# A change to a kernel

A Trainium2 kernel in raw Bass. Each change is traced through the code before it is run; then its result is given, and at the end why.

## The inputs

From the reference program:

~~~python
D_MODEL = 2048
BATCH = 1
SEQ = 256
DEPTH = 2
MIX_WIDTH = 2048
CONV_WIDTH = 1024
CONV_KERNEL = 31
MOBA_HEADS = 8
MOBA_HEAD_DIM = 128
MOBA_WIDTH = MOBA_HEADS * MOBA_HEAD_DIM
MOBA_BLOCK = 256
MOBA_TOPK = 3
MOBA_QCHUNK = 32
EVEN_IN = 3 * CONV_WIDTH + 4 * MOBA_WIDTH
DSA_HEADS = 16
DSA_HEAD_DIM = 128
DSA_WIDTH = DSA_HEADS * DSA_HEAD_DIM
Q_LORA = 512
KV_LORA = 256
IDX_HEADS = 16
IDX_DIM = 64
DSA_TOPK_MAX = 256
DSA_QCHUNK = 128
ODD_IN = Q_LORA + KV_LORA + IDX_DIM + IDX_HEADS + DSA_WIDTH
N_EVEN = (DEPTH + 1) // 2
N_ODD = DEPTH // 2
EPS = 1e-6
DEPTH_2 = 1
CHUNK = 64
GDN_HEAD_DIM = 128
GDN_WIDTH = D_MODEL // 2
GDN_HEADS = GDN_WIDTH // GDN_HEAD_DIM
SC_WIDTH = D_MODEL - GDN_WIDTH
GDN_CONV = 4
SC_CONV = 3
FFN_CONV = 3
N_MEM = 256
XATTN_HEADS = 4
XATTN_HEAD_DIM = D_MODEL // XATTN_HEADS
D_FF = ((8 * D_MODEL // 3 + 255) // 256) * 256
N_MIX_IN = 4 * GDN_WIDTH + 2 * GDN_HEADS + 3 * SC_WIDTH
_drawn_inputs = setup_inputs
def setup_inputs(seed=0):
    out = dict(first_inputs(seed))
    for name, value in second_inputs(seed + 1).items():
        if name != "x":
            out[name + "_2"] = value
    return out
def setup_inputs(seed=0):
    import zlib
    import numpy as np
    out = dict(_drawn_inputs(seed))
    spreads = {}
    factors = {'even_norm': 7.387,
     'even_b_glu': 8.0,
     'even_b_dw': 5.939,
     'even_conv_ln_g': 8.0,
     'even_conv_ln_b': 8.0,
     'even_b_pw': 6.928,
     'odd_norm': 4.069,
     'odd_q_norm': 5.566,
     'odd_kv_norm': 8.0,
     'odd_ik_ln_g': 5.506,
     'odd_ik_ln_b': 6.53,
     'mix_norm_2': 3.703,
     'gdn_out_norm_2': 34.821,
     'xattn_norm_2': 8.0,
     'mem_norm_2': 8.0,
     'ffn_norm_2': 21.149,
     'final_norm_2': 7.853}
    for name, (base, spread) in spreads.items():
        noise = np.random.default_rng([zlib.crc32(name.encode()), seed]).standard_normal(out[name].shape)
        drawn = base * np.exp(spread * noise) if base else spread * noise
        out[name] = jnp.asarray(drawn.astype(out[name].dtype))
    for name, factor in factors.items():
        out[name] = (out[name] * factor).astype(out[name].dtype)
    return out
~~~

## The kernel

This version passes the check below. Parts that the changes do not touch are left out, as marked.

~~~python
from contextlib import ExitStack, contextmanager
import numpy as np
import concourse.bass as bass
from concourse import mybir
F32 = mybir.dt.float32
F32R = mybir.dt.float32r
ACT = mybir.ActivationFunctionType
ALU = mybir.AluOpType
AX_X = mybir.AxisListType.X
P = 128
T = 256
TT = T // P
D = 2048
KT = D // P
EPS = 1e-6
NEG = -1.0e30
CW = 1024
CT = CW // P
TAPS = 31
HEADS = 8
MOBA_SCALE = DSA_SCALE = 128 ** -0.5
TAKEN = -3.0e38
DSA_HEADS = 16
Q_LORA, KV_LORA = 512, 256
QT, CKT = Q_LORA // P, KV_LORA // P
IDX_HEADS, IDX_DIM = 16, 64
DSA_TOPK = T // 4
GH = 8
CHUNK = 64
N_MEM = 256
XH = 4
X_SCALE = (D // XH) ** -0.5
XT = D // XH // P
D_FF = 5632
FT = D_FF // P
# ... lines 36 to 42 stand in the diff
RING = 2
LAG = 3
ACC = 2
STG = 4
PAD = 4
class Seg:
    def __init__(self, name, units, kt, staged=False, wide=False):
        self.name, self.units, self.kt, self.staged, self.wide = name, units, kt, staged, wide
        self.gated = name in ("e_gt", "e_gt1", "e_agate", "o_gate0", "o_gate1", "g_z")
        self.paired = staged or self.gated or name in ("e_k", "e_q", "o_iq", "o_q", "g_c", "x_q", "x_k")
        self.kq = kt // 4
        self.k0 = 8 if name in ("e_out", "g_out") else 0
        self.per_chunk = 2 if wide else max(2, 2 * KT // kt)
def segments():
    s = [Seg("e_gt", 4, 16), Seg("e_val", 4, 16, True), Seg("e_gt1", 4, 16), Seg("e_val1", 4, 16, True), Seg("e_k", 8, 16),
         Seg("e_q", 8, 16), Seg("e_v", 8, 16, wide=True), Seg("e_bgate", 8, 16),
         Seg("e_agate", 8, 16), Seg("e_pw", 8, 8, True), Seg("e_out", 16, 16, wide=True),
         Seg("o_small", 7, 16), Seg("o_gate0", 8, 16), Seg("o_iq", 8, 4),
         Seg("o_gate1", 8, 16), Seg("o_q", 16, 4), Seg("o_out", 16, 16, wide=True),
         Seg("g_qkv", 24, 16, True), Seg("g_ab", 1, 16), Seg("g_z", 8, 16),
         Seg("g_c", 8, 16), Seg("g_h", 8, 16, True), Seg("g_b", 8, 16, True),
         Seg("g_out", 16, 16, wide=True),
         Seg("x_k", 16, 16), Seg("x_v", 16, 16, wide=True), Seg("x_q", 16, 16), Seg("x_out", 16, 16, wide=True)]
    for p, (_, tiles) in enumerate(FFN_PARTS):
        s += [Seg(f"f_up{p}", 2 * tiles, 16, True), Seg(f"f_down{p}", 16, tiles, wide=True)]
    n = c = f = w = paired = gated = 0
    st = STG
    for g in s:
        g.n0, g.s0, g.c0, g.d0, g.f0, g.w0 = n, st, c, paired, f, w
        g.chunks = (g.units + g.per_chunk - 1) // g.per_chunk
        n += g.units
        c += g.chunks
        g.g0 = gated
        gated += g.units if g.gated else 0
        paired += g.units if g.paired else 0
        st += g.units if g.staged else 0
        f += 0 if g.wide else g.units
        w += g.units // 4 if g.wide else 0
    return {g.name: g for g in s}
class Chain:
    def __init__(self, eng, sem):
        self.eng, self.sem, self.n, self.reg = eng, sem, 0, None
    def count(self):
        return self.n if self.reg is None else self.n + self.reg
    def link(self, ins):
        self.n += 1
        ins.then_inc(self.sem, 1)
        self.eng.wait_ge(self.sem, self.count())
    @contextmanager
    def loop(self, first, end, step):
        n0 = self.n
        with self.eng.Fori(first, end) as i:
            self.reg = (i - first) * step if step else None
            yield i
        assert self.n - n0 == step, f"the loop's body has {self.n - n0} links, not {step}"
        self.reg = None
        self.n = n0 + step * (end - first)
def param_rows(a):
    def row(x):
        return x.rearrange("a (m p) -> (a m) p", p=P)
    tables = [[("even_norm", row(a["even_norm"])), ("b_glu", row(a["even_b_glu"])), ("b_dw", row(a["even_b_dw"])),
               ("cln_g", row(a["even_conv_ln_g"])), ("cln_b", row(a["even_conv_ln_b"])), ("b_pw", row(a["even_b_pw"])),
               ("odd_norm", row(a["odd_norm"])), ("q_norm", row(a["odd_q_norm"])), ("kv_norm", row(a["odd_kv_norm"])),
               ("mix_norm", row(a["mix_norm_2"])), ("x_norm", row(a["xattn_norm_2"])), ("gdn_out", a["gdn_out_norm_2"])],
              [("mem_norm", row(a["mem_norm_2"])), ("ffn_norm", row(a["ffn_norm_2"])),
               ("sc_conv", a["sc_conv_2"].rearrange("a j (m p) -> (a j m) p", p=P)),
               ("ik_g", a["odd_ik_ln_g"]), ("ik_b", a["odd_ik_ln_b"])],
# ... lines 110 to 168 left out
def build(nc, a, out):
    S = segments()
# ... lines 171 to 180 left out
    KB = 1024
# ... lines 182 to 211 left out
    SCR = at[0]
    at[0] += 8 * KB + 256
    AR = at[0]
# ... lines 215 to 227 left out
    pe_pt = place("pe_pt", [P, 2, TT, T], off=SCR + 4 * KB)
    p_third = place("p_third", [P, TT, T], off=XSQ)
    small = place("small", [P, 3, 8], off=SCR + 8 * KB)
    gate = place("gate", [P, DSA_HEADS, T], off=AR)
# ... lines 232 to 309 left out
    def p_slot(a_):
        return (a_ - A_ODD) % 3 if A_ODD <= a_ < A_X else a_ % 2
# ... lines 312 to 317 left out
    ps = [nc.alloc_psum_tensor(f"ps{i}", [P, 512], F32) for i in range(8)]
    acc = ps[0:ACC]
    names = ["params_loaded", "tables_loaded", "tables_turned", "x_loaded00", "x_loaded01", "x_loaded10", "x_loaded11", "gain_loaded", "first_loaded", "first_hi", "first_lo", "consts_ready", "rows_turned", "params_ready",
# ... lines 321 to 325 left out
             "o_ready", "o_drained", "out_scaled_dve", "out_scaled_act", "stored",
# ... lines 327 to 331 left out
    sem = {n: nc.alloc_semaphore(n) for n in names}
# ... lines 333 to 343 left out
    H_GROUPS = {"conv": 0, "qe": 2, "ya": 4, "cq": 6, "cq_again": 7, "gate": 8, "gdn": 12, "xattn": 16}
# ... lines 345 to 350 left out
    def gate_tile(k):
# ... lines 352 to 364 left out
    def gated_tile(g, jj):
        to, first = {"e_gt": (sig, 0), "e_gt1": (sig, 4), "e_bgate": (bg, 0), "e_agate": (ag, 0), "o_gate0": (gate, 0), "o_gate1": (gate, 8),
# ... lines 367 to 370 left out
    def chunk_src(g, c, k):
        cols2 = g.per_chunk * P
        w1, w2 = a["even_w_in"][0], a["w_mix_in_2"][0]
        start = {"e_gt": (w1, CW), "e_val": (w1, 0), "e_gt1": (w1, CW + 4 * P), "e_val1": (w1, 4 * P),
# ... lines 375 to 379 left out
                 "o_iq": (a["odd_w_iq"][0], 0), "o_q": (a["odd_w_qb"][0], 0), "o_out": (a["odd_w_out"][0], 0),
# ... lines 381 to 397 left out
    def wide_src(g, i, b):
        where = {"e_v": (a["even_w_in"][0], 5 * CW, 0), "e_out": (a["even_w_out"][0], 0, 0), "o_out": (a["odd_w_out"][0], 0, 0),
# ... lines 400 to 470 left out
    def _(pool):
# ... lines 472 to 499 left out
        pool.wait_ge(sem["o_drained"], A_ODD + DSA_HEADS)
# ... lines 501 to 522 left out
        pool.wait_ge(sem["h_ready"], H_GROUPS["gdn"] + 4)
# ... lines 524 to 544 left out
    def pair(g, c):
        if g.name == "o_out" and c == 0:
# ... lines 547 to 571 left out
    def _(pe):
# ... lines 573 to 625 left out
        def wide_unit(g, j, cat, tiles_ready, act0, parts=range(TT), tile=None):
            n, c, q = g.n0 + j, j // 4, j % 4
            slot, group = n % WHL, g.w0 + c
            pe.wait_ge(sem["lo_ready"], n + 1)
            for t in parts:
                o, toks = pair(g, c)[t], slice(t * P, (t + 1) * P)
                if q == 0 and group >= 2:
                    pe.wait_ge(sem["emptied"], 2 * (group - 2) + t + 1)
                for kk in range(g.kq):
                    step = q * g.kq + kk
                    k = (step + g.k0) % g.kt
                    if c == 0 and t == 0:
                        if tiles_ready is not None and step % 4 == 0:
                            pe.wait_ge(sem["h_ready"], tiles_ready + step // 4 + 1)
                        if act0 is not None and k % 2 == 0:
                            pe.wait_ge(sem["act_ready"], act0 + k // 2 + 1)
                    first, end = step == 0, step == g.kt - 1
                    hi, lo = quarter(whi[slot], g, kk), quarter(wlo[slot], g, kk)
                    rows_of = cat[:, k] if tile is None else tile(k)
                    mm(o[:], rows_of[:, 0, toks], hi, start=first, stop=False)
                    mm(o[:], rows_of[:, 0, toks], lo, start=False, stop=False)
                    ins = mm(o[:], rows_of[:, 1, toks], hi, start=False, stop=end)
                if q == 3 and t == 0:
                    ins.then_inc(sem["row_ready"], 1)
            if t == TT - 1:
                ins.then_inc(sem["acc_ready"], 1)
        def wide_seg(name, cat=None, tiles_ready=None, act0=None, first=0, norm=None, rows_apart=False, tile=None):
            g = S[name]
            if rows_apart:
                for j in range(first, g.units - 4):
                    wide_unit(g, j, h_cat if cat is None else cat, tiles_ready, act0, tile=tile)
                for t in range(TT):
                    for j in range(g.units - 4, g.units):
                        wide_unit(g, j, h_cat if cat is None else cat, tiles_ready, act0, (t,), tile=tile)
                return
            for j in range(first, g.units):
                wide_unit(g, j, h_cat if cat is None else cat, tiles_ready, act0, tile=tile)
# ... lines 663 to 730 left out
        def e_values(h, a_):
            o = ps[6 + a_ % 2]
            mm(o[:, 0:T], ve[:, 0, h * P:(h + 1) * P], pe_pt[:, a_ % 2, 0, :], start=True, stop=False)
            return mm(o[:, P:T], ve[:, 1, h * P:(h + 1) * P], pe_pt[:, a_ % 2, 1, 0:P], start=False, stop=True)
# ... lines 735 to 743 left out
        def e_heads_beside(u0):
            def also(j):
# ... lines 746 to 755 left out
                if 4 <= u_ < 4 + HEADS:
# ... lines 757 to 760 left out
                    e_values(h, h).then_inc(sem["o_ready"], 1)
# ... lines 762 to 765 left out
                if u_ == 12:
                    pe.wait_ge(sem["conv_total"], 2)
                    pe.wait_ge(sem["masked"], HEADS)
                    mm(ps[3][:, 0:T], ones[:], xsq[:], start=True, stop=True).then_inc(sem["conv_var"], 1)
            return also
        seg("e_bgate", also=e_heads_beside(0))
        seg("e_agate", also=e_heads_beside(8), read="agate_read")
        seg("e_pw", tiles_ready=H_GROUPS["conv"])
        wide_seg("e_out", tiles_ready=H_GROUPS["qe"], rows_apart=True)
        turn_first(1)
        seg("o_small", norm=1)
        def key_beside(j):
            if j == 0:
                pe.wait_ge(sem["cq_sq"], 1)
                for t in range(QT):
                    mm(ps[2][:, 0:T], ones[:], osq[:, t, :], start=(t == 0), stop=(t == QT - 1))
                for t in range(CKT):
                    mm(ps[3][:, 0:T], ones[:], osq[:, QT + t, :], start=(t == 0), stop=(t == CKT - 1))
                mm(ps[4][:, 0:T], ones[0:IDX_DIM, :], ik[0:IDX_DIM, :], start=True, stop=True).then_inc(sem["cq_stat"], 1)
            if j == 2:
                pe.wait_ge(sem["ik_sq"], 1)
                mm(ps[5][:, 0:T], ones[0:IDX_DIM, :], ikt[0:IDX_DIM, :], start=True, stop=True).then_inc(sem["ik_var"], 1)
            if j == 4:
                for kt in range(TT):
                    ins = nc.tensor.transpose(ps[7][:, T + kt * IDX_HEADS:T + (kt + 1) * IDX_HEADS],
                                              iw[IW, kt * P:(kt + 1) * P], ident[IW, IW])
                ins.then_inc(sem["iw_turned"], 1)
        def index_beside(j):
            if j == 0:
                pe.wait_ge(*emptied(S["o_iq"], 8))
                pe.wait_ge(sem["iw_ready"], 1)
                pe.wait_ge(sem["ik_copied"], 16)
            for p in ((0, 1), (2,), (3, 4), (5,), (6, 7), (), (), ())[j]:
                two = (2 * p, 2 * p + 1)
                if p >= 3:
                    pe.wait_ge(sem["relu_ready"], two[1] - 5)
                for qt in range(TT):
                    for h in two:
                        r = slice(IDX_DIM * (h % 2), IDX_DIM * (h % 2) + IDX_DIM)
                        keys, c = (qt + 1) * P, qt * P
                        ins = mm(ps[2 + h % 6][:, c:c + keys], iq[r, p, qt * P:(qt + 1) * P], ik[r, 0:keys],
                                 start=True, stop=True)
                        if qt == TT - 1:
                            ins.then_inc(sem["idx_ready"], 1)
        seg("o_gate0", also=key_beside)
        seg("o_iq", H_GROUPS["cq"], rhs=cq_cat)
        seg("o_gate1", also=index_beside, read="tiles_read")
        def uk_turn(h):
            pe.wait_ge(ukv_loaded[h % UKV], 32 * (h // UKV + 1))
            if h >= 1:
                pe.wait_ge(sem["ukt_ready"], h)
            for ct in range(CKT):
                cols = slice(ct * P, (ct + 1) * P)
                ins = nc.tensor.transpose(ps[5][:, cols], ukv[:, h % UKV, 0, cols], ident[:])
            ins.then_inc(sem["uk_turned"], 1)
        def values_keys(h):
            pe.wait_ge(sem["ukt_ready"], h + 1)
            if h >= 2:
                pe.wait_ge(sem["vk_drained"], h - 1)
            o = ps[6 + h % 2]
            for kt in range(TT):
                keys = slice(kt * P, (kt + 1) * P)
                for ct in range(CKT):
                    mm(o[:, keys], ckv[:, ct, keys], ukv[:, h % UKV, 1, ct * P:(ct + 1) * P],
                       start=(ct == 0), stop=(ct == CKT - 1))
            for ct in range(CKT):
                ins = mm(o[:, T:2 * T], ukt[:, h % 2, ct * P:(ct + 1) * P], ckv[:, ct, :],
# ... lines 833 to 845 stand in the diff
            pe.wait_ge(*emptied(S["o_q"], h + 1))
            pe.wait_ge(sem["vk_drained"], h + 1)
            pe.wait_ge(sem["masked"], a_ - 1)
            for qt in range(TT):
                ins = mm(ps[2 + a_ % 2][:, span(qt)], qo[:, h, qt * P:(qt + 1) * P], vk_tile(h)[:, 1, 0:(qt + 1) * P],
                         start=True, stop=True)
            ins.then_inc(sem["scores_ready"], 1)
        def dsa_turn(h):
            a_ = A_ODD + h
            pe.wait_ge(sem["p_ready"], a_ + 1)
            pe.wait_ge(sem["pt_ready"], a_)
            for kt in range(TT):
                for qt in range(kt, TT):
                    ins = nc.tensor.transpose(ps[4][:, (kt + qt) * P:(kt + qt + 1) * P],
                                              p_half(a_, qt)[:, kt * P:(kt + 1) * P], ident[:])
            ins.then_inc(sem["pt_turned"], 1)
        def dsa_values(h):
            a_ = A_ODD + h
            pe.wait_ge(sem["pt_ready"], a_ + 1)
            if h == 0:
                pe.wait_ge(*emptied(S["o_q"], 16))
            pe.wait_ge(sem["o_drained"], a_ - 1)
            o, v = O_BANKS[h % 2], vk_tile(h)[:, 0]
            mm(o[:, 0:T], v[:, 0:P], pe_pt[:, a_ % 2, 0, :], start=True, stop=False)
            mm(o[:, P:T], v[:, P:T], pe_pt[:, a_ % 2, 1, 0:P], start=False, stop=True).then_inc(sem["o_ready"], 1)
        for s in range(DSA_HEADS + 3):
            if s < DSA_HEADS:
                dsa_scores(s)
            if 2 <= s < DSA_HEADS + 2:
                dsa_turn(s - 2)
            if s >= 3:
                dsa_values(s - 3)
            if s + V_AHEAD < DSA_HEADS:
# ... lines 879 to 887 stand in the diff
        seg("g_qkv", norm=2)
        tr = nc.tensor.transpose
        rows_ = [slice(b * CHUNK, (b + 1) * CHUNK) for b in range(P // CHUNK)]
        first, second = rows_
        def four(o, lhs, rhs):
            for i in range(4):
                ins = mm(o[:, i * P:(i + 1) * P], lhs(i), rhs(i), start=True, stop=True)
            return ins
        def chunks4(o, lhs, rhs, half=0):
            for i in range(4):
                for r in rows_:
                    c = (4 * half + i) * CHUNK
                    ins = mm(o[r, c:c + CHUNK], lhs(i, r), rhs(i, r), start=True, stop=True)
            return ins
        def turn4(o, src):
            for i in range(4):
                ins = tr(o[:, i * P:(i + 1) * P], src(i), ident[:])
            return ins
        def tile(t, hh, name):
            return lambda i: gt[2 * t + hh][name][:, i, :]
        def small(t, hh, name):
            return lambda i, r: gt[2 * t + hh][name][r, i, :]
        def eye(i, r):
            return ident[r, r]
        def ab_turn():
            pe.wait_ge(*emptied(S["g_ab"], 1))
            for t in range(TT):
                ins = tr(ps[2][:, 2 * GH * t:2 * GH * (t + 1)], ab[0:2 * GH, t * P:(t + 1) * P], ident[0:2 * GH, 0:2 * GH])
            return ins
        def cumsum():
            pe.wait_ge(sem["masks_ready"], 1)
            after(pe, "log_decay")
            lg = sm["lg"]
            for t in range(TT):
                r = lg[:, t * GH:(t + 1) * GH]
                mm(ps[3][:, t * GH:(t + 1) * GH], mat["triu"][:], r, start=True, stop=True)
                ins = mm(ps[3][:, 16 + t * GH:16 + (t + 1) * GH], ones[:], r, start=True, stop=True)
            return ins
        def l2_sum(s):
            after(pe, "l2_square", s)
            return mm(ps[4][:], ones[:], l2[:].rearrange("p a t -> p (a t)"), start=True, stop=True)
        def log_rows(t, hh):
            after(pe, "l2_scale", 7)
            if t:
                after(pe, "attn", 0, 1)
                if hh:
                    pe.wait_ge(sem["posted"], S["g_b"].s0 + 8)
            one = lambda name: lambda i: sm[name][:, t * GH + 4 * hh + i:t * GH + 4 * hh + i + 1].to_broadcast([P, P])
            four(bank_x(t, hh), one("lg"), lambda i: mat["triu"][:])
            return four(bank_y(t, hh), one("beta"), lambda i: ident[:])
        def qk(which, t, hh):
            return lambda i: qkv[:, which * GH + 4 * hh + i, t * P:(t + 1) * P]
        def gram(t, hh):
            after(pe, "beta_decay" if t else "log_diff", t, hh)
            four(bank_x(t, hh), qk(1, t, hh), qk(1, t, hh))
            return four(query_bank(t, hh), qk(1, t, hh), qk(0, t, hh))
        def a_turn(t, hh):
            after(pe, "a_t", t, hh)
            return chunks4(bank_x(t, hh), lambda i, r: gt[2 * t + hh]["AT"][r, i, r], eye)
        def pow2(t, hh):
            after(pe, "attn" if t else "low", t, hh)
            chunks4(bank_y(t, hh), small(t, hh, "LT"), small(t, hh, "L"), 0)
            return chunks4(bank_y(t, hh), small(t, hh, "L"), small(t, hh, "LT"), 1)
        def pow4(t, hh):
            after(pe, "pow2_c", t, hh)
            after(pe, "aoff", t, hh)
# ... lines 954 to 1056 left out
        for name, key in steps.of("pe", 14):
            if (name, key) == ("o_turn", (1,)):
                after(pe, "o_gate", 0)
                wide_unit(S["g_out"], 0, h_cat, H_GROUPS["gdn"], None)
            go(name, *key)
        wide_seg("g_out", tiles_ready=H_GROUPS["gdn"], first=1, norm=4)
# ... lines 1063 to 1072 left out
        def x_values(h, a_):
            for d in range(XT):
                o = ps[6 + d // 2][:, (d % 2) * T:(d % 2 + 1) * T]
                c = (XT * h + d) * P
                for kt in range(TT):
                    ins = mm(o, xv[:, kt, c:c + P], pe_pt[:, a_ % 2, kt, :], start=(kt == 0), stop=(kt == 1))
# ... lines 1079 to 1097 left out
        def head_values(h):
# ... lines 1099 to 1101 left out
            x_values(h, a_).then_inc(sem["o_ready"], 1)
# ... lines 1103 to 1115 left out
        wide_unit(x_out, 0, h_cat, H_GROUPS["xattn"], None)
        head_scores(3)
        wide_unit(x_out, 1, h_cat, H_GROUPS["xattn"], None)
        head_turn(3)
        head_values(3)
        wide_seg("x_out", tiles_ready=H_GROUPS["xattn"], first=2, rows_apart=True)
# ... lines 1122 to 1126 left out
    def _(act):
# ... lines 1128 to 1206 left out
        def split_to(n1):
            for n in range(st["split"], n1):
                g, j = seg_of_unit[n]
                split(g, j, n)
            st["split"] = max(st["split"], n1)
        def drain_to(n1):
            for n in range(st["drained"], n1):
                drain(seg_of_unit[n][0], n)
            st["drained"] = max(st["drained"], n1)
# ... lines 1216 to 1219 left out
        def seg(name, late=None, unrolled=False, tail=None):
            g = S[name]
            straight = g.units % 4 != 0 or g.name == "o_small" or unrolled or g.per_chunk > 2 or g.gated
            for j in range(g.units if straight else 4):
                split_to(g.n0 + j + 1)
                drain_to(g.n0 + j + 1 - LAG)
# ... lines 1226 to 1239 left out
        def section(name, ahead=WHL):
            drain_to(S[name].n0)
# ... lines 1242 to 1265 left out
        def wide_seg(name, beside):
            g = S[name]
            for j in range(g.units):
                split_to(g.n0 + j + 1)
                drain_to(g.n0 + j + 1 - LAG)
# ... lines 1271 to 1298 left out
        def halved_norm(k, roots, halves, g, then):
            drain_to(S[then].n0)
# ... lines 1301 to 1360 left out
        def pt_step(a_, pt, src, used, h):
            act.wait_ge(sem["pt_turned"], a_ + 1)
            if h >= 2:
                act.wait_ge(used, h - 1)
            cols = 2 * T if a_ >= A_X else P + T
            af(flat(pt[:, a_ % 2])[:, 0:cols], src[:, 0:cols], ACT.Copy).then_inc(sem["pt_ready"], 1)
        def e_heads_beside(u0):
            def also(i, b):
                u_ = u0 + 4 * i + b
                if 6 <= u_ < 6 + HEADS:
                    h = u_ - 6
                    pt_step(h, pe_pt, ps[4 + h % 2], sem["o_ready"], h)
# ... lines 1373 to 1378 left out
                if u_ == 14:
                    act.wait_ge(sem["conv_centred"], 1)
                    act.wait_ge(sem["o_ready"], HEADS)
# ... lines 1382 to 1390 left out
        drain_to(agate.n0 + 6)
# ... lines 1392 to 1394 left out
        drain_to(agate.n0 + 7)
        functions_to("e_agate", 6)
        def conv_round(q):
            act.wait_ge(sem["agate_read"], q + 1)
            h_round(H_GROUPS["conv"] + q, 1, lambda _: conv[:, 4 * q:4 * q + 4],
                    lambda _: act.wait_ge(sem["conv_silu"], 4 * q + 4), 4 * q)
        def qe_round(q):
            if q == 0:
                act.wait_ge(sem["acc_ready"], agate.n0 + 8)
                act.wait_ge(sem["o_drained"], HEADS)
            h_round(H_GROUPS["qe"] + q, 1, lambda _: qe[:, 4 * q:4 * q + 4], lambda _: None, CT + 4 * q)
        def ya_round(q):
            if q == 0:
                act.wait_ge(sem["acc_ready"], pw.n0 + 8)
            h_round(H_GROUPS["ya"] + q, 1, lambda _: ya[:, 4 * q:4 * q + 4],
                    lambda _: act.wait_ge(sem["posted"], pw.s0 + 4 * q + 4), 4 * q)
        split_to(pw.n0 + 2)
        conv_round(0)
        split_to(pw.n0 + 3)
        conv_round(1)
        section("e_pw")
        functions_to("e_agate", 8)
        seg("e_pw", lambda i, b: qe_round(4 * i + b - 1) if 4 * i + b in (1, 2) else None)
        for j in range(3):
            split_to(e_out.n0 + j + 1)
            drain_to(pw.n0 + 6 + j)
        ya_round(0)
        ya_round(1)
        wide_seg("e_out", lambda c: squares(S["e_out"], c))
        halved_norm(1, 2, 1, S["e_out"], "o_small")
        seg("o_small")
        split_to(S["o_gate0"].n0 + 2)
        drain_to(S["o_gate0"].n0)
        af(osq[:, 0:QT], cq[:], ACT.Square)
        act.wait_ge(*emptied(S["o_small"], S["o_small"].units))
        af(osq[:, QT:QT + CKT], ckv[:], ACT.Square).then_inc(sem["cq_sq"], 1)
        def key_beside(i, b):
            if 4 * i + b == 2:
                act.wait_ge(sem["cq_stat"], 1)
                af(orq[:, 0, :], ps[2][:, 0:T], ACT.Sqrt, bias=eps[:], scale=1.0 / Q_LORA)
                af(orq[:, 1, :], ps[3][:, 0:T], ACT.Sqrt, bias=eps[:], scale=1.0 / KV_LORA).then_inc(sem["cq_std"], 1)
            if 4 * i + b == 4:
                act.wait_ge(sem["ik_var"], 1)
                af(rstd[IK], ps[5][IK, 0:T], ACT.Sqrt, bias=eps[IK], scale=1.0 / IDX_DIM).then_inc(sem["ik_std"], 1)
            if 4 * i + b == 5:
                act.wait_ge(sem["cq_normed"], 1)
                af(cq_hi[:], cq[:], ACT.Copy).then_inc(sem["hhi_ready"], 1)
        def relu_step(h):
            act.wait_ge(sem["idx_ready"], h + 1)
            if h >= 2:
                act.wait_ge(sem["idx_added"], h - 1)
            af(relu[:, h % 2], ps[2 + h % 6][:, 0:P + T], ACT.Relu).then_inc(sem["relu_ready"], 1)
        def index_beside(i, b):
            j = 4 * i + b
            for h in INDEX_AT[j]:
                relu_step(h)
        seg("o_gate0", key_beside)
        seg("o_iq", tail="o_gate0")
        seg("o_gate1", index_beside)
        split_to(S["o_q"].n0 + 2)
        drain_to(S["o_q"].n0 - 2)
        split_to(S["o_q"].n0 + 3)
        act.wait_ge(sem["tiles_read"], 1)
        h_round(H_GROUPS["cq_again"], 1, lambda q: cq[:], lambda q: None)
        drain_to(S["o_q"].n0)
        functions_to("o_gate1", 6)
        def vk_copy(h):
            act.wait_ge(sem["vk_ready"], h + 1)
            if h >= VKS:
                act.wait_ge(sem["o_ready"], A_ODD + h - VKS + 1)
            af(flat(vk_tile(h)), ps[6 + h % 2][:], ACT.Copy).then_inc(sem["vk_drained"], 1)
        def ukt_copy(h):
            act.wait_ge(sem["uk_turned"], h + 1)
            if h >= 2:
                act.wait_ge(sem["vk_ready"], h - 1)
# ... lines 1470 to 1481 stand in the diff
        def gate_round(q):
            act.wait_ge(sem["o_drained"], A_ODD + 4 * q + 4)
            if q == 1:
                act.wait_ge(sem["vk_ready"], DSA_HEADS)
            if q % 2 == 0:
                act.wait_ge(sem["scores_ready"], A_ODD + 4 * q + 8)
# ... lines 1488 to 1497 stand in the diff
                ukt_copy(s + V_AHEAD + 1)
            if s in (1, 3, 5, 7):
# ... lines 1500 to 1509 stand in the diff
            gained_squares(c)
        wide_seg("o_out", mix_squares)
        drain_to(S["g_qkv"].n0)
        table_for_roots()
        square_row(S["o_out"], 0)
        act.wait_ge(sem["gained"], 7)
        square(x[:, 0, 3 * WIDE:], 1, 0, 3)
        root_of(0, "half_totalled", 2, "half_std")
        root_of(0, "half_totalled", 3, "half_std", 1)
        split_to(S["g_qkv"].n0 + 3)
        square_row(S["o_out"], 1)
        act.wait_ge(sem["gained"], 8)
        square(last_row, 1, 1, 3)
        root_of(1, "totalled", 3, "std_ready")
        root_of(1, "totalled", 4, "std_ready", 1)
        halved_rows(2, 4, S["o_out"], [row_of(x, c) for c in range(3)] + [last_row])
        def silu_behind(i, b):
            if b == 3 and not (isinstance(i, int) and i == 0):
                late_silu(i - 1)
        seg("g_qkv", silu_behind)
        ach = Chain(act, sem["act_chain"])
        t3 = lambda name, n=TT: sm[name][:].rearrange("p (t h) -> p t h", t=n)
        flat4 = lambda t: t[:].rearrange("p a t -> p (a t)")
        def ab_exp():
            act.wait_ge(sem["gdn_loaded"], 32)
            after(act, "ab_copy")
            af(t3("beta"), t3("abt")[:, :, 0:GH], ACT.Sigmoid)
            ach.link(af(sm["sp"][:], sm["at"][:], ACT.Abs))
            ach.link(af(sm["sp"][:], sm["sp"][:], ACT.Exp, scale=-1.0))
            af(sm["alog"][:], sm["alog"][:], ACT.Exp)
            return af(sm["sp"][:], sm["sp"][:], ACT.Ln, bias=1.0)
        def cum_exp():
            after(act, "cumsum")
            af(sm["gcum"][:], ps[3][:, 0:16], ACT.Copy)
            return af(sm["eg"][:], ps[3][:, 0:16], ACT.Exp)
        def to_last_exp():
            after(act, "to_last")
            return af(sm["dl"][:], sm["dl"][:], ACT.Exp)
        def l2_square(s):
            if s >= 1:
                after(act, "l2_scale", s - 1)
            else:
                act.wait_ge(sem["qkv_silu"], 6)
                after(act, "ab_turn")
            return af(l2[:], qkv[:, 2 * s:2 * s + 2, :], ACT.Square)
        def l2_root(s):
            after(act, "l2_sum", s)
            return af(l2[:].rearrange("p a t -> p (a t)"), ps[4][:], ACT.Sqrt, bias=eps[:])
        def decay_q(t, hh):
            after(act, "log_rows", t, hh)
            return af(flat4(gt[2 * t + hh]["eg"]), bank_x(t, hh)[:], ACT.Exp)
        def decay(t, hh):
            after(act, "log_diff", t, hh)
            return af(gt[2 * t + hh]["dT"][:], gt[2 * t + hh]["dT"][:], ACT.Exp)
        def copier(step, bank_, name):
            def go(t, hh):
                after(act, step, t, hh)
                return af(flat4(gt[2 * t + hh][name]), bank_(t, hh)[:], ACT.Copy)
            return go
        def small_copier(step, name):
            def go(t, hh):
                after(act, step, t, hh)
                return af(flat4(gt[2 * t + hh][name]), bank_x(t, hh)[:, 0:4 * CHUNK], ACT.Copy)
            return go
        heads = lambda v: v.rearrange("p (h c) -> p h c", h=4)
        rows_ = [slice(b * CHUNK, (b + 1) * CHUNK) for b in range(P // CHUNK)]
# ... lines 1576 to 1634 left out
        drain_to(S["g_b"].n0 + 8)
# ... lines 1636 to 1675 left out
        for j in range(x_v.units):
            split_to(x_v.n0 + j + 1)
            drain_to(x_v.n0 + j + 1 - LAG)
# ... lines 1679 to 1690 left out
        def heads_beside(v):
            for h in range(XH - 1):
                if v == XT * h + 8:
                    exp_step(A_X + h)
                if v == XT * h + 9:
                    pt_step(A_X + h, pe_pt, ps[4 + h % 2], sem["o_ready"], A_X + h)
        for j in range(16):
            split_to(S["x_q"].n0 + j + 1)
            drain_to(S["x_q"].n0 + j + 1 - LAG)
# ... lines 1700 to 1707 left out
        for q in range(3):
            split_to(S["x_out"].n0 + q + 1)
            drain_to(S["x_q"].n0 + 14 + q)
# ... lines 1711 to 1717 left out
        pt_step(A_X + 3, pe_pt, ps[5], sem["o_ready"], A_X + 3)
# ... lines 1719 to 1721 left out
        for p in range(3):
# ... lines 1723 to 1734 left out
            for j in range(down.units):
                split_to(down.n0 + j + 1)
                drain_to(down.n0 + j + 1 - LAG)
# ... lines 1738 to 1756 left out
    def _(dve):
# ... lines 1758 to 1831 left out
        def split_to(n1):
            for n in range(st["split"], n1):
                g, j = seg_of_unit[n]
                split(g, j, n)
            st["split"] = max(st["split"], n1)
# ... lines 1837 to 2013 left out
        def mask_step(a_, bias, scale, bank_=None):
            dve.wait_ge(sem["scores_ready"], a_ + 1)
            if a_ >= 2:
                dve.wait_ge(sem["pt_turned"], a_ - 2 if A_ODD <= a_ < A_X else a_ - 1)
# ... lines 2018 to 2036 left out
        def e_heads_beside(u0):
            taps = conv_taps(220, 7)
            def also(i, b):
# ... lines 2040 to 2048 left out
                if 7 <= u_ < 7 + HEADS:
                    h = u_ - 7
                    dve.wait_ge(sem["o_ready"], h + 1)
# ... lines 2052 to 2074 left out
        h_rest(H_GROUPS["conv"], 0, conv[:, 0:4])
        split_to(pw.n0 + 3)
        h_rest(H_GROUPS["conv"], 1, conv[:, 4:8])
        section("e_pw")
        seg("e_pw", lambda i, b: h_rest(H_GROUPS["qe"], 4 * i + b - 1, qe[:, 16 * i + 4 * b - 4:16 * i + 4 * b], CT)
# ... lines 2080 to 2083 left out
        for q in range(2):
            h_rest(H_GROUPS["ya"], q, ya[:, 4 * q:4 * q + 4])
# ... lines 2086 to 2088 left out
        def key_beside(i, b):
# ... lines 2090 to 2112 left out
            if 4 * i + b == 6:
                dve.wait_ge(sem["hhi_ready"], H_GROUPS["cq"] + 1)
# ... lines 2115 to 2118 left out
                    .then_inc(sem["iw_ready"], 1)
        def index_add(h):
            dve.wait_ge(sem["relu_ready"], h + 1)
            if h:
                dve.wait_ge(sem["idx_added"], h)
            for qt in range(TT):
                w = iwt[:, qt, h:h + 1]
                total_, score = isum[:, span(qt)], relu[:, h % 2, span(qt)]
                if h == 0:
                    ins = nc.vector.tensor_scalar(total_, score, w, None, ALU.mult)
                else:
                    ins = stt(total_, score, w, total_, ALU.mult, ALU.add)
            ins.then_inc(sem["idx_added"], 1)
        def index_beside(i, b):
            j = 4 * i + b
            for h in INDEX_AT[j]:
                index_add(h)
            if j == 7:
                dve.wait_ge(sem["idx_added"], IDX_HEADS)
                ch.link(tt(iwork[:], isum[:], causal[:], ALU.add))
                top_k(3)
        rounds = [0]
        def top_k(n1):
            for r in range(rounds[0], n1):
                qt = r % 2
                ch.link(nc.vector.max(top8[:, qt, :], iwork[:, span(qt)]))
                ch.link(nc.vector.match_replace(out=iwork[:, span(qt)], in_to_replace=top8[:, qt, :],
                                                in_values=iwork[:, span(qt)], imm_value=TAKEN))
            rounds[0] = max(rounds[0], n1)
        seg("o_gate0", key_beside, unrolled=True)
        seg("o_iq")
        seg("o_gate1", index_beside, unrolled=True, sums_first=True)
        split_to(S["o_q"].n0 + 2)
        post_to(S["o_q"].n0 - 2)
        top_k(5)
        post_to(S["o_q"].n0 - 1)
        split_to(S["o_q"].n0 + 3)
        dve.wait_ge(sem["hhi_ready"], H_GROUPS["cq_again"] + 1)
        tt(h_lo[:, 0:QT], cq[:], h_hi[:, 0:QT].bitcast(F32), ALU.subtract).then_inc(sem["h_ready"], 1)
        post_to(S["o_q"].n0)
        def choose(i, b):
            j = 4 * i + b
            if 3 <= j < 14:
                top_k(min(j + 3, 2 * DSA_TOPK // 8))
            if j == 14:
                ch.link(nc.vector.tensor_scalar(iwork[:], iwork[:], 0.5 * TAKEN, NEG, ALU.is_gt, ALU.mult))
                tt(dbias[:], iwork[:], causal[:], ALU.add).then_inc(sem["top_ready"], 1)
        seg("o_q", choose, unrolled=True)
        post_to(S["o_out"].n0)
        def gate_rest(q):
            dve.wait_ge(sem["hhi_ready"], H_GROUPS["gate"] + q + 1)
            cat, first = gate_group(q)
            hi_, lo_ = cat[:, first:first + 4, 0], cat[:, first:first + 4, 1]
            tt(lo_, gate[:, 4 * q:4 * q + 4], hi_.bitcast(F32), ALU.subtract).then_inc(sem["h_ready"], 1)
        dve.wait_ge(sem["top_ready"], 1)
        dve.wait_ge(sem["gated"], S["o_gate1"].g0 + 8)
        for s in range(DSA_HEADS + 3):
            if s < DSA_HEADS:
                mask_step(A_ODD + s, dbias, DSA_SCALE)
            if 1 <= s <= DSA_HEADS:
                scale_step(A_ODD + s - 1)
            if s >= 3:
                h = s - 3
                dve.wait_ge(sem["o_ready"], A_ODD + h + 1)
                tt(gate[:, h, :], gate[:, h, :], O_BANKS[h % 2][:, 0:T], ALU.mult).then_inc(sem["o_drained"], 1)
            if s in (2, 4, 6, 8):
# ... lines 2185 to 2194 stand in the diff
            add(S["o_out"], c)
            gain(gain1, c, SQUARES[1] + 4 * c, 0)
        wide_seg("o_out", o_step, rows_apart=True)
        post_to(S["g_qkv"].n0)
        def two_norms(t, squared, totalled, std, rstd, count):
            one, root1 = tok_rstd1[:, t:t + 1], root[:, 1, t:t + 1]
            total_of(t, squared).then_inc(sem[totalled], 1)
            ch.link(total_of(t, squared, 1))
            inverse_of(t, std, count, tok_rstd1).then_inc(sem[rstd], 1)
            dve.wait_ge(sem[rstd], count)
            ch.link(tt(root1, root1, one, ALU.mult))
            tt(root1, root1, one, ALU.mult).then_inc(sem[totalled], 1)
            ch.link(inverse_of(t, std, count + 1, tok_rstd, 1))
            tt(tok_rstd[:, t:t + 1], tok_rstd[:, t:t + 1], one, ALU.mult).then_inc(sem[rstd], 1)
            dve.wait_ge(sem[rstd], count + 1)
        last = x[:, 1, 3 * WIDE:]
        add_row(S["o_out"], 0)
        dve.wait_ge(sem["squared"], SQUARES[2] - 3)
        tt(x[:, 0, 3 * WIDE:], x[:, 0, 3 * WIDE:], gain1[:, 3 * WIDE:], ALU.mult).then_inc(sem["gained"], 1)
        two_norms(0, SQUARES[2] - 2, "half_totalled", "half_std", "half_rstd", 2)
        scaled(2, x, 0)
        scaled(2, x, 1)
        split_to(S["g_qkv"].n0 + 2)
        add_row(S["o_out"], 1)
        dve.wait_ge(sem["emptied"], 2 * S["o_out"].w0 + 8)
        two = lambda v: v.rearrange("p (a t) -> p a t", a=2)
        tt(last_row, two(last), two(gain1[:, 3 * WIDE:]), ALU.mult).then_inc(sem["gained"], 1)
        two_norms(1, SQUARES[2], "totalled", "std_ready", "rstd_ready", 3)
        one_scaled(2, x)
        ch.link(tt(last, last, gain1[:, 3 * WIDE:], ALU.mult))
        turned_rows(2, x)
        seg("g_qkv", links=12)
        t3 = lambda name, n=TT: sm[name][:].rearrange("p (t h) -> p t h", t=n)
        all4 = lambda m: m[:].unsqueeze(1).to_broadcast([P, 4, P])
        b4 = lambda bank_: bank_[:].rearrange("p (h c) -> p h c", h=4)
        s4 = lambda bank_: bank_[:, 0:4 * CHUNK].rearrange("p (h c) -> p h c", h=4)
        all4c = lambda m: m[:].unsqueeze(1).to_broadcast([P, 4, CHUNK])
        rows_ = [slice(b * CHUNK, (b + 1) * CHUNK) for b in range(P // CHUNK)]
        def ab_copy():
            after(dve, "ab_turn")
            dve.wait_ge(sem["gdn_loaded"], 32)
            ch.link(nc.vector.tensor_copy(sm["abt"][:], ps[2][:, 0:32]))
            return tt(t3("at"), t3("abt")[:, :, GH:2 * GH], sm["dtb"][:].unsqueeze(1).to_broadcast([P, TT, GH]), ALU.add)
        def log_decay():
            after(dve, "ab_exp")
            ch.link(stt(sm["lg"][:], sm["at"][:], 0.0, sm["sp"][:], ALU.max, ALU.add))
            return stt(t3("lg"), t3("lg"), -1.0, sm["alog"][:].unsqueeze(1).to_broadcast([P, TT, GH]), ALU.mult, ALU.mult)
        def to_last():
            after(dve, "cum_exp")
            return tt(sm["dl"][:], ps[3][:, 16:32], sm["gcum"][:], ALU.subtract)
        def factors():
            after(dve, "to_last_exp")
            return tt(sm["bg"][:], sm["beta"][:], sm["eg"][:], ALU.mult)
        def l2_scale(s):
            after(dve, "l2_root", s)
            r = l2[:]
            ch.link(nc.vector.reciprocal(r, r))
            v = qkv[:, 2 * s:2 * s + 2, :]
            return stt(v, v, (P ** -0.5) if s < 4 else 1.0, r, ALU.mult, ALU.mult)
        def log_diff(t, hh):
            if t:
                after(dve, "decay_q", t, hh)
            else:
                after(dve, "log_rows", t, hh)
            dve.wait_ge(sem["masks_ready"], 1)
            for i in range(4):
# ... lines 2261 to 2375 left out
        def ysc_rest(q):
            dve.wait_ge(sem["hhi_ready"], H_GROUPS["gdn"] + q + 1)
# ... lines 2378 to 2391 left out
        for q in range(2):
            dve.wait_ge(sem["hhi_ready"], H_GROUPS["gdn"] + q + 3)
# ... lines 2394 to 2427 left out
        def x_drain(h):
            dve.wait_ge(sem["o_ready"], A_X + h + 1)
# ... lines 2430 to 2444 left out
        def o_rest(q):
            h_rest(H_GROUPS["xattn"], q, xk[:, 4 * q:4 * q + 4])
# ... lines 2447 to 2516 left out
~~~

## The check

Each version is built for the chip and then run in the instruction-level simulator with its race detector on. The run must end, and the outputs must be finite and agree with the reference within bounds. A version can fail by a data race, a semaphore race, a deadlock, NaN or inf, wrong values, a read of memory that it has not written, or a refusal by the build. The simulator fills memory that was never written with NaN and refuses most reads of bytes that still belong to an earlier tile. The race detector takes semaphore waits and drains, with what follows from them, as order. Queue order serves between TensorE's matmuls and transposes, except in the row-tile case below; on another engine it does not order a compute instruction's write after an earlier compute instruction's read, whatever the distance. It also counts as data races, when nothing orders them, two engines on one PSUM bank and 32-partition quadrant, reads included; two matmuls from different row tiles of one tiling mode into one bank and quadrant; and two Pool instructions in which different Q7 cores both read or both write the same 16 partitions, the cores being counted from each operand's start partition. A wait on an engine's compute instruction covers its earlier compute instructions. Most reads of SBUF or PSUM bytes last written under another tensor's name are refused, padding included.

## Change 1, to the kernel above

~~~diff
--- before.py
+++ after.py
@@ -36,7 +36,7 @@
 A_ODD, A_X = HEADS, HEADS + DSA_HEADS
 FFN_PARTS = [(0, 16), (16, 16), (32, 12)]
 WIDE = 4 * P
-V_AHEAD = 7
+V_AHEAD = 6
 INDEX_AT = ((), (), (0, 1, 2), (3, 4, 5), (6, 7, 8), (9, 10, 11), (12, 13, 14, 15), ())
 NORMS = ("even_norm", "odd_norm", "mix_norm", "x_norm", "mem_norm", "ffn_norm")
 WHL = 4
@@ -833,13 +833,13 @@
                          start=(ct == 0), stop=(ct == CKT - 1))
             ins.then_inc(sem["vk_ready"], 1)
         def values_beside(j):
-            if j == 1:
+            if j == 3:
                 pe.wait_ge(sem["ckv_normed"], 1)
                 pe.wait_ge(sem["idx_added"], IDX_HEADS)
                 uk_turn(0)
-            if j >= 2 and j % 2 == 0:
-                values_keys(j // 2 - 1)
-                uk_turn(j // 2)
+            if j >= 4 and j % 2 == 0:
+                values_keys(j // 2 - 2)
+                uk_turn(j // 2 - 1)
         seg("o_q", H_GROUPS["cq_again"], rhs=h_cat, also=values_beside)
         def dsa_scores(h):
             a_ = A_ODD + h
@@ -879,9 +879,9 @@
                 values_keys(s + V_AHEAD)
             if s + V_AHEAD + 1 < DSA_HEADS:
                 uk_turn(s + V_AHEAD + 1)
-            if s in (10, 14, 18):
+            if s in (11, 16, 18):
                 pe.wait_ge(sem["vk_drained"], DSA_HEADS)
-                wide_unit(S["o_out"], (s - 10) // 4, None, H_GROUPS["gate"], None, tile=gate_tile)
+                wide_unit(S["o_out"], (s - 10) // 3, None, H_GROUPS["gate"], None, tile=gate_tile)
         pe.wait_ge(sem["masked"], A_ODD + DSA_HEADS)
         wide_seg("o_out", tiles_ready=H_GROUPS["gate"], first=3, tile=gate_tile, rows_apart=True)
         turn_first(2)
@@ -1470,12 +1470,13 @@
             af(ukt[:, h % 2, :], ps[5][:, 0:KV_LORA], ACT.Copy).then_inc(sem["ukt_ready"], 1)
         def values_beside(i, b):
             j = 4 * i + b
-            if j == 4:
+            if j == 6:
                 ukt_copy(0)
-            if j >= 5 and j % 2:
-                vk_copy((j - 5) // 2)
-                ukt_copy((j - 5) // 2 + 1)
+            if j >= 7 and j % 2:
+                vk_copy((j - 7) // 2)
+                ukt_copy((j - 7) // 2 + 1)
         seg("o_q", values_beside, tail="o_gate1", unrolled=True)
+        drain_to(S["o_out"].n0 - 2)
         vk_copy(V_AHEAD - 1)
         ukt_copy(V_AHEAD)
         drain_to(S["o_out"].n0)
@@ -1488,10 +1489,10 @@
             cat, first = gate_group(q)
             af(cat[:, first:first + 4, 0], gate[:, 4 * q:4 * q + 4], ACT.Copy).then_inc(sem["hhi_ready"], 1)
         for s in range(DSA_HEADS + 2):
+            if s >= 2:
+                pt_step(A_ODD + s - 2, pe_pt, ps[4], sem["o_ready"], A_ODD + s - 2)
             if s < DSA_HEADS:
                 exp_step(A_ODD + s)
-            if s >= 2:
-                pt_step(A_ODD + s - 2, pe_pt, ps[4], sem["o_ready"], A_ODD + s - 2)
             if s + V_AHEAD < DSA_HEADS:
                 vk_copy(s + V_AHEAD)
             if s + V_AHEAD + 1 < DSA_HEADS:
@@ -1500,10 +1501,8 @@
                 split_to(S["o_out"].n0 + (s + 1) // 2)
             if s in (8, 12, 16):
                 gate_round((s - 8) // 4)
-            if s == 12:
+            if s == 13:
                 split_to(S["o_out"].n0 + 5)
-            if s == 16:
-                split_to(S["o_out"].n0 + 6)
         gate_round(3)
         def mix_squares(c):
             squares(S["o_out"], c)
@@ -2185,10 +2184,8 @@
                 split_to(S["o_out"].n0 + s // 2)
             if s in (9, 13, 17):
                 gate_rest((s - 9) // 4)
-            if s == 13:
+            if s == 14:
                 split_to(S["o_out"].n0 + 5)
-            if s == 17:
-                split_to(S["o_out"].n0 + 6)
         gate_rest(3)
         dve.wait_ge(sem["gain1_loaded"], 16)
         def o_step(c):
~~~

### Trace

1. The hunks, in order.
 - `V_AHEAD` goes from 7 to 6.
 - PE `values_beside`: the first `uk_turn(0)` moves from j=1 to j=3, and the later pairs shift by one head. It touches ps[5], ps[6], ps[7], `ukt` and `vk_ready`/`uk_turned`.
 - PE DSA loop: the early `o_out` units move to s in (11, 16, 18), with index `(s - 10) // 3`.
 - ACT `values_beside`: `ukt_copy(0)` is at j=6 and the `vk_copy` pairs start at j=7. A `drain_to(S["o_out"].n0 - 2)` is added after the segment.
 - ACT DSA loop: `pt_step(s-2)` is moved before `exp_step(s)`.
 - ACT: `split_to(n0+5)` is at s=13, and `split_to(n0+6)` is removed.
 - DVE: `split_to(n0+5)` is at s=14, and `split_to(n0+6)` is removed.

2. Do the heads issued beside `o_q` still meet the heads issued in the loop? On PE, j=3 gives `uk_turn(0)`. At j=4 come `values_keys(0)` and `uk_turn(1)`. At j=8 come `values_keys(2)` and `uk_turn(3)`. At j=14 come `values_keys(5)` and `uk_turn(6)`. The loop at s=0 then issues `values_keys(6)` and `uk_turn(7)`, and at s=9 `values_keys(15)`. On ACT, j=6 gives `ukt_copy(0)`, j=7 gives `vk_copy(0)`, `ukt_copy(1)`, and j=15 gives `vk_copy(4)`, `ukt_copy(5)`. The tail gives `vk_copy(5)`, `ukt_copy(6)`, and the loop at s=0 `vk_copy(6)`, `ukt_copy(7)`. No head is lost or repeated.

3. Can PE and ACT block each other beside `o_q`? ACT at j drains units up to j-3, and with ACC = 2 PE unit j needs unit j-2 emptied. PE `values_keys(0)` at j=4 waits `ukt_ready` 1, set by ACT at j=6, which first drains unit 3 and waits on `uk_turned` 1; both come from PE at j=3. ACT at j=7 drains unit 4 and takes `vk_ready` 1 from PE at j=4. At the end, ACT at j=15 drains unit 12 and needs PE j=12. The added drain takes unit 13, whose own banks need unit 11, emptied at ACT j=14. Then `vk_copy(5)` needs PE j=14, whose unit needs unit 12. The chain moves forward. The DVE half of the pairing is left out, but its printed order in `o_q` is unaltered.

4. Are ps[5] to ps[7] free when first used? `uk_turn(0)` keeps `pe.wait_ge(sem["idx_added"], IDX_HEADS)`, which follows the last ReLU reads of the index banks. `values_keys(h)` keeps its `vk_drained` wait from h=2. The smaller lead makes `vk_copy(s+6)` ask for an earlier head's `o_ready` at a given s, so slot reuse needs less progress than before. VKS is left out, but the demand only shrinks.

5. Does the swapped `pt_step`/`exp_step` order close a cycle? At ACT step s, `pt_step` waits `pt_turned` from PE `dsa_turn(s-2)` in step s. That needs `p_ready` from DVE `scale_step(s-2)` in DVE step s-1, which needs `exp_step(s-2)`, two ACT steps back. PE `dsa_scores(s)` waits `masked` for head s-2 and `vk_drained` s+1, both older. For s=8 this means turn(6), scale(6) at DVE 7 and exp(6) at ACT 6. No term needs exp(s). The `used` wait asks for head s-4's values, issued at PE step s-1. The swap closes.

6. Which `o_out` units does the PE loop issue? `(11-10)//3` is 0, `(16-10)//3` is 2, and `(18-10)//3` is 2. Then `wide_seg(..., first=3)` takes the rest. Unit 1 is never issued and unit 2 is issued twice. `acc_ready` still counts 16 units, but steps 4 to 7 of group 0 are missing and steps 8 to 11 are added twice. That alone is a value fault in output columns 0 to 511; the waits of unit 2 at s=16 need following first.

7. Unit 0 at s=11: `lo_ready` n0+1 was prepared by DVE at s=2. `h_ready` must reach 8 + 0 + 1 = 9, from `gate_rest(0)` at DVE s=9. That step waits `o_ready` for head 6, which PE issues at s=9. ACT `gate_round(0)` at s=8 needs head 3 drained and eight heads' scores. `vk_drained` 16 comes from ACT s=9. Unit 0 runs. The split of unit 4 into slot 0 at ACT s=13 and DVE s=14 follows PE step 11, so the moved splits do not stall on it.

8. Unit 2 at s=16: `q = 2`, `kq = 4`, first step = 8, and c = 0, t = 0. The line `pe.wait_ge(sem["h_ready"], tiles_ready + step // 4 + 1)` therefore waits for 8 + 2 + 1 = 11. The earlier groups of `H_GROUPS` account for the first 8, and each `gate_rest(q)` raises it by one. So 11 requires `gate_rest(2)`. DVE issues that in `if s in (9, 13, 17)`, at s=17.

9. What does DVE need to get there? In its step s=17, before `gate_rest`, h = 14 and the line `dve.wait_ge(sem["o_ready"], A_ODD + h + 1)` waits for head 14. PE issues `dsa_values(s - 3)` for head 14 only at s=17, after the wide unit that sits at the end of s=16. By the end of PE step 16 only heads 0 to 13 have raised `o_ready`. So PE waits for `h_ready` 11, DVE waits for head 14's `o_ready`, and each holds the other.

10. Could another increment release it? ACT `gate_round(2)` at s=16 needs `o_drained` A_ODD+12 and `scores_ready` A_ODD+16; both are reachable, but it raises `hhi_ready`, not `h_ready`. ACT then blocks at s=17 in `pt_step(15)`, whose turn belongs to PE step 17. The unit intended for index 1 would have asked for 10, reached at DVE s=13; the passing schedule placed unit 2 at s=18, after `dsa_values(14)`. The waits on a semaphore are queue waits that no reordering skips, and the PE reorder described in the Trainium skill's page "TensorE: Matmul & The Clock Gate" only pulls weight loads ahead; matmuls stay in program order.

11. Removed `split_to(n0+6)` on both engines: `wide_seg` begins with `split_to(g.n0 + j + 1)` on ACT, so unit 5 would be prepared later. The point lies behind the stall and adds no earlier fault.

12. Weighing: the lead change, the drain and the swap hold. The index arithmetic yields unit 2 at s=16, and its `h_ready` wait forms a cycle with DVE's `o_ready` wait on every schedule. The duplicated and missing product would spoil values, but the run would not reach the output. The forecast is a hang in the DSA loop at PE step 16.

Verdict before the run: it deadlocks (chance of passing: 2 in 100).

### Result

The version deadlocked.

~~~text
DeadlockException: Deadlock detected!
simulate(): machine quiescent with 44 timeline(s) still parked — deadlock:
  core 0 I-13745: parked on SemWait { wait: SyncWait { sync_type: semaphore, id: 159, ant_name: Some("pt_turned"), wait_mode: sem_ge_imm, wait_value: Some(24), wait_reg: None }, receive_overhead_ns: 4 }
  core 0 I-16968: parked on SemWait { wait: SyncWait { sync_type: semaphore, id: 161, ant_name: Some("o_ready"), wait_mode: sem_ge_imm, wait_value: Some(23), wait_reg: None }, receive_overhead_ns: 7 }
  core 0 I-19131: parked on SemWait { wait: SyncWait { sync_type: semaphore, id: 115, ant_name: Some("lo_ready"), wait_mode: sem_ge_reg, wait_value: None, wait_reg: Some("SP_tmp_358") }, receive_overhead_ns: 0 }
  core 0 I-5448: parked on SemWait { wait: SyncWait { sync_type: semaphore, id: 140, ant_name: Some("h_ready"), wait_mode: sem_ge_imm, wait_value: Some(11), wait_reg: None }, receive_overhead_ns: 29 }
[cut]
~~~

## Trying a fix

Steps 6 to 9 found this fault. The parked wait for `h_ready` 11 is unit 2's at s=16; `o_ready` 23 is head 14's wait in DVE step 17 (A_ODD + 15). `(s - 10) // 3` must become a divisor giving 0, 1, 2. The message is cut.

~~~diff
--- before.py
+++ after.py
@@ -882,5 +882,5 @@
             if s in (11, 16, 18):
                 pe.wait_ge(sem["vk_drained"], DSA_HEADS)
-                wide_unit(S["o_out"], (s - 10) // 3, None, H_GROUPS["gate"], None, tile=gate_tile)
+                wide_unit(S["o_out"], (s - 10) // 4, None, H_GROUPS["gate"], None, tile=gate_tile)
         pe.wait_ge(sem["masked"], A_ODD + DSA_HEADS)
         wide_seg("o_out", tiles_ready=H_GROUPS["gate"], first=3, tile=gate_tile, rows_apart=True)
~~~

With divisor 4, steps 11, 16 and 18 issue units 0, 1 and 2. Unit 1 waits for `h_ready` 10, raised at DVE s=13; unit 2 waits for 11, raised at DVE s=17 after head 14's values from PE s=17. Each unit is issued once, so the sum is whole again. The remaining risk is a race or wait that the deadlock hid in the shorter lead, the swapped ACT steps or the later split of unit 5, whose helpers are partly left out. Chance of passing: 88 in 100.

The patched version passed the check.

The run confirms in the simulator, not on a chip, that units 0, 1 and 2 at steps 11, 16 and 18 neither stall nor spoil the outputs. The patch cures the fault and gives up nothing of the change. "must become a divisor" is too strong: keeping `// 3` with steps (11, 14, 18) also yields 0, 1, 2. The lead, the drain and the swap passed together; none was tested alone.

## Why change 1 failed

The rule comes from the code: an in-order engine cannot pass a semaphore wait whose increment depends on its own later work. Before the change, `(s - 10) // 4` gave 0, 1, 2 at steps 10, 14 and 18, so unit 2 came after head 14's values. A chip would hang too, since the Trainium skill's page "Debugging Trainium Hangs" names unsatisfiable semaphore waits as a cause.

The trace in hindsight. One detail of step 7 is false: `o_out` begins at unit 127, so `n % WHL` puts its units 0 and 4 in slot 3, not slot 0. They do share a slot, so the step's conclusion stands. Steps 8 and 9 decided the case and hold, and step 10's `pt_step(15)` matches the parked `pt_turned` wait. The deadlock shows that PE got as far as s=16, so the shorter lead, the added drain and the `pt_step` swap did not stall it before that; the pass of the patched version covers them in the simulator for the whole run. Step 6's missing unit 1 and doubled unit 2 were never run to an output, and the patched version has neither. Step 3 leans on PE and DVE segment bodies that are left out; step 4's claim about slot reuse holds whatever the left-out value of `VKS` is. Neither step carries the finding.

To carry over. When early work units are moved to new loop steps and their index is computed from the step, list the index at every listed step. For each unit check that its waits can be met without anything that this engine issues after the unit.
